# Attention and convolution block with gated feed-forward and final RMS norm

A Trainium2 kernel in Tile, and a series of changes to it. Each change is traced through the code, then its result is given.

The kernel runs one block over 1072 tokens (16 meta, 1024 prompt, 32 sample), with features on the 128 partitions and tokens in columns. Products with the projection weights split each fp32 operand into a high and a low float32r part and accumulate three matmuls in PSUM (as in `mm3`). `rms_steps` is a generator: TensorE sums squares per 128-token block into `ss`, VectorE and GpSimd form the inverse root in `stat`, ScalarE scales `ident` into `diag`, and TensorE broadcasts the factors into `R`. The final stage walks `ENDS`, adds the last of the three `CHUNKS` of the down projection to `X`, and runs `final` for one position while the next position's matmuls are issued. Tile's dependency tracking on tiles orders the engines, and manual scheduling regions fix the issue order on the engines they name.

## The inputs

The reference program's inputs, by name, type and shape:

~~~text
x_prompt: float32 [1, 1024, 1024]
x_sample: float32 [1, 32, 1024]
cache_k_meta: float32 [1, 1, 16, 2, 64]
cache_v_meta: float32 [1, 1, 16, 2, 64]
cache_k_win: float32 [1, 1, 128, 2, 64]
cache_v_win: float32 [1, 1, 128, 2, 64]
state_conv_a: float32 [1, 1, 30, 512]
state_conv_ffn: float32 [1, 1, 2, 2816]
meta_tokens: float32 [16, 1024]
rel_bias_table: float32 [32, 8]
norm_mix: float32 [1, 1024]
w_in: float32 [1, 1024, 1792]
conv_dw_w: float32 [1, 31, 512]
conv_dw_b: float32 [1, 512]
conv_ln_g: float32 [1, 512]
conv_ln_b: float32 [1, 512]
attn_sinks: float32 [1, 8]
w_out: float32 [1, 1024, 1024]
norm_ffn: float32 [1, 1024]
w_up: float32 [1, 1024, 5632]
ffn_dw_w: float32 [1, 3, 2816]
ffn_dw_b: float32 [1, 2816]
w_down: float32 [1, 2816, 1024]
norm_final: float32 [1024]
~~~

## The kernel

This version passes the check below. Parts that the changes do not touch are left out, as marked.

~~~python
import math
import numpy as np
import concourse.bacc as bacc
import concourse.bass as bass
import concourse.tile as tile
from concourse import mybir
from concourse.bass_utils import run_bass_kernel_spmd
F32 = mybir.dt.float32
F32R = mybir.dt.float32r
AF = mybir.ActivationFunctionType
ALU = mybir.AluOpType
PSUM = bass.MemoryType.PSUM
DRAM = bass.MemoryType.DRAM
P = 128
D = 1024
KD = D // P
NMETA = 16
SEQ = 1024
NPR = NMETA + SEQ
NS = 32
T = NPR + NS
CHUNK = 64
NCH = SEQ // CHUNK
DCONV = 512
NCV = DCONV // P
CW = 31
DFF = 2816
NF = DFF // P
GF = 2
NG = NF // GF
FW = 3
NB = 32
LINE = 384
REL0 = 271
EPS = 1e-6
HD = 64
TB = ((0, 336), (336, 384), (720, 352))
H0 = NMETA - 4
OB = ((H0, 336 - H0), (336, 384), (720, 352))
YB = ((NMETA, 320), (336, 384), (720, 352))
EXTW = CW - 1 + NPR + CW - 1 + NS
ACCW = EXTW - (CW - 1)
SOFF = NPR + CW - 1
AW = (336 - H0, 384, ACCW - 720)
NPB = 8
TGS = [3.0, 3.0, 1000.0, 1000.0]
TGW = [3.0, 5.0, 6.5, 3.5, 1000.0, 1000.0, 5.0, 1000.0, 1000.0, 1000.0, 3.5, 3.5, 1000.0, 1000.0, 1000.0, 1000.0, 1000.0, 1000.0, 3.0, 3.0, 1000.0, 1000.0, 1000.0, 1000.0, 1000.0, 1000.0, 7.0, 3.5, 3.5, 3.5]
TA = [2.01, 2.74, 5.63, 6.64, 4.22, 3.28, 2.42, 2.68, 2.08, 1.57, 2.08, 2.08, 3.18, 1.41, 2.1, 0.85, 4.71, 3.21, 5.98, 2.57]
TH = 5.9
WAYS = 2
BS = ((1, 0), (1, 1), (2, 0), (2, 1))
PF = 7
START = (((0, 0), (1, 0)), ((0, 1),), ((0, 2),), ((1, 1),), ((1, 2),))
WRM = 18
FS = 1
ENDN = 400
ENDS = ((NMETA + 256, ENDN), (NMETA + 656, ENDN), (NMETA, 256))
LNW = (4, 3, 9, 6, 11, 3, 11)
RS = (3, 4, 36)
WOC = (0, 2, 1, 3)
WLD = True
MANUAL = {mybir.EngineType.PE, mybir.EngineType.Activation}
MANEND = MANUAL | {mybir.EngineType.DVE}
SCA = [1, 3, 3, 3, 1, 1, 3, 2, 3, 3, 3, 1, 2, 3, 0, 1, 1, 3, 2, 2]
LN0 = 14
LNS = 21
FILL = [4, 6, 6, 2, 3, 3, 6, 1, 3, 3, 1, 4, 5, 0, 3, 6, 0, 3, 0, 3]
ORDER = [2, 3, 8, 9, 4, 5, 10, 11, 12, 13, 6, 7]
SEGS = (((0, 1, 2),), ((0, 1, 2),), ((0, 1, 2),), ((0,), (1,), (2,)))
CSD = ['12', '00']
AH = (1, 2, 1, 3, 5, 4, 5)
AG = (('00', '02'), ('h',), ('l',), ('10',), ('12',))
AT = (1, 8)
AT2 = 13
AFE = (0, 3, 18, 19)
GXW = FW - 1 + NPR + FW - 1 + NS
GOW = GXW - (FW - 1)
GS = NPR + FW - 1
MW = NMETA + 1
SEG = 3 * CHUNK
SCW = SEG + MW
KW = SEQ + MW * (-(-SEQ // SEG))
NPRE = 10
PNS = (266, 264)
PAT = (H0, H0 + 2 * 266)
TAT = (0, 266)
CHUNKS = ((0, 8), (8, 16), (16, 22))
NSUM = 1
RM = ((17, 23, 38), (33, 39, 43), (41, 46, 53))
VR = 16
BW = SEG + 2 * NMETA
SSW = 128 + NS + NMETA + 1
def _offsets(sizes):
    out, at = {}, 0
    for name, n in sizes:
        out[name] = (at, n)
        at += n
    return out, at
PRM, NPRM = _offsets([("g1", KD), ("g2", KD), ("g3", KD), ("cw", NCV * CW), ("cb", NCV), ("lg", NCV),
                      ("lb", NCV), ("fw", NF * FW), ("fb", NF), ("fst", NF * (FW - 1))])
def build():
    nc = bacc.Bacc("TRN2", target_bir_lowering=False, num_devices=1)
    def din(name, *shape):
        return nc.dram_tensor(name, shape, F32, kind="ExternalInput").ap()
    def dout(name, *shape):
        return nc.dram_tensor(name, shape, F32, kind="ExternalOutput").ap()
# ... lines 107 to 120 left out
    vmeta = din("vmeta", NMETA, P)
    yT = dout("yT", P, KD, T - NMETA)
    kmp = dout("kmp", P, NMETA)
    vmp = dout("vmp", P, NMETA)
# ... lines 125 to 131 left out
    with tile.TileContext(nc, schedule_with_timeline_sim=True) as tc:
        with tc.tile_pool(name="cons", bufs=1) as cp, tc.tile_pool(name="wp", bufs=2) as wp, \
                tc.tile_pool(name="xp", bufs=1) as xp, tc.tile_pool(name="dr", bufs=1, space=DRAM) as dp:
            body(nc, tc, cp, wp, xp, dp, locals())
    return nc
def body(nc, tc, cp, wp, xp, dp, io):
# ... lines 138 to 141 left out
    def pool(name, side):
        cm = tc.tile_pool(name=name, bufs=1, side=side, reuse_waits="tile")
        return cm, cm.__enter__()
    def close(cm):
        cm.__exit__(None, None, None)
    def new(pl, name, *shape, dt=F32):
        return pl.tile([P, *shape], dt, tag=name, name=name)
    prm = cp.tile([P, NPRM], F32, tag="prm", name="prm")
    ident = cp.tile([P, P], F32, tag="ident", name="ident")
    ones = cp.tile([P, P], F32, tag="ones", name="ones")
    stat = cp.tile([P, 48], F32, tag="stat", name="stat")
    stout = cp.tile([P, NF, 4], F32, tag="stout", name="stout")
    def pcol(name, i):
        o, _ = PRM[name]
        return prm[:, o + i:o + i + 1]
    nc.vector.memset(ones, 1.0)
    nc.vector.memset(stat, 1.0)
    mhalf = cp.tile([P, 4], F32, tag="mhalf", name="mhalf")
    nc.vector.memset(mhalf, -0.5)
    rbt = new(xp, "rb", T)
    rb = [rbt[:, t0:t0 + n] for t0, n in TB]
    cH, ph = pool("h", "right")
    HI, LO = [None] * 3, [None] * 3
    for z, name, b in ((HI, "hi", 0), (HI, "hi", 2), (LO, "lo", 2), (HI, "hi", 1), (LO, "lo", 1), (LO, "lo", 0)):
        z[b] = new(ph, f"{name}{b}", KD, TB[b][1], dt=F32R)
    cC, pc = pool("acc", "left")
    acc = new(pc, "acc", NCV, ACCW)
    cG, pg = pool("glu", "left")
    glu = new(pg, "glu", NCV, EXTW)
    def flat(v):
        return v.rearrange("p a b -> p (a b)")
    def wload(src, dma_lo=False, dst=None):
        raw = wp.tile([P, 1024], F32, tag="raw", name="raw")
        nc.sync.dma_start(raw, src)
        hi, lo = dst or (wp.tile([P, 1024], F32R, tag="whi", name="whi"),
                         wp.tile([P, 1024], F32R, tag="wlo", name="wlo"))
        nc.scalar.copy(hi, raw)
        if dma_lo:
            nc.scalar.activation(lo, raw, AF.Copy, scale=-1.0)
            nc.gpsimd.dma_start(lo, raw, accum_op=ALU.add)
        else:
            nc.vector.tensor_tensor(out=lo, in0=raw, in1=hi.bitcast(F32), op=ALU.subtract)
        return hi, lo
    def wraw(src):
        raw = wp.tile([P, 1024], F32, tag="raw", name="raw")
        nc.sync.dma_start(raw, src)
        return raw
    def wsplit(raw, dst=None, dve=False):
        hi, lo = dst or (wp.tile([P, 1024], F32R, tag="whi", name="whi"),
                         wp.tile([P, 1024], F32R, tag="wlo", name="wlo"))
        nc.scalar.copy(hi, raw)
        if dve:
            nc.vector.tensor_tensor(out=lo, in0=raw, in1=hi.bitcast(F32), op=ALU.subtract)
        else:
            nc.scalar.activation(lo, raw, AF.Copy, scale=-1.0)
            nc.gpsimd.dma_start(lo, raw, accum_op=ALU.add)
        return hi, lo
    def split(hi, lo, src):
        nc.scalar.copy(hi, src)
        nc.vector.tensor_tensor(out=lo, in0=src, in1=hi.bitcast(F32), op=ALU.subtract)
    def mm3(ps, ks, whi, wlo, xhi, xlo, first=True, last=True):
        n = len(ks)
        for i, k in enumerate(ks):
            nc.tensor.matmul(ps, whi(k), xhi(k), start=first and i == 0, stop=False)
            nc.tensor.matmul(ps, whi(k), xlo(k), start=False, stop=False)
            nc.tensor.matmul(ps, wlo(k), xhi(k), start=False, stop=last and i == n - 1)
    def rms_steps(sums, c, div, R):
        parts = sums if isinstance(sums, list) else [sums]
        n = parts[0].shape[-1]
        subs = list(range(0, n - P, P)) + [n - P]
        ns = len(subs)
        ss = R[:, 400:400 + ns]
        v, t, r = (stat[:, c + ns * i:c + ns * i + ns] for i in range(3))
        for i, at in enumerate(subs):
            for j, z in enumerate(parts):
                nc.tensor.matmul(ss[:, i:i + 1], z[:, at:at + P], ones[:, 0:1], start=j == 0, stop=j == len(parts) - 1)
        nc.vector.tensor_scalar(out=v, in0=ss, scalar1=1.0 / div, scalar2=EPS, op0=ALU.mult, op1=ALU.add)
        nc.gpsimd.tensor_tensor(out=r, in0=v, in1=mhalf[:, :ns], op=ALU.pow)
        nc.vector.scalar_tensor_tensor(out=t, in0=r, scalar=-0.5, in1=r, op0=ALU.mult, op1=ALU.mult)
        nc.vector.tensor_tensor(out=t, in0=t, in1=v, op=ALU.mult)
        nc.vector.scalar_tensor_tensor(out=r, in0=t, scalar=1.5, in1=r, op0=ALU.add, op1=ALU.mult)
        yield
        for i in range(ns):
            nc.scalar.activation(diag[i], ident, AF.Copy, scale=r[:, i:i + 1])
        yield
        for i, at in enumerate(subs):
            nc.tensor.matmul(R[:, at:at + P], ones, diag[i], start=True, stop=True)
        yield R[:, :n]
    def sq_sum(x, sums, sq, k, eng=None):
        if k == 0:
            nc.scalar.activation(sums, x, AF.Square)
            return
        nc.scalar.activation(sq, x, AF.Square)
        (eng or nc.vector).tensor_tensor(out=sums, in0=sums, in1=sq, op=ALU.add)
    def gsplit(hi, lo, x, g):
        nc.scalar.activation(hi, x, AF.Copy, scale=g)
        nc.vector.scalar_tensor_tensor(out=lo, in0=x, scalar=g, in1=hi.bitcast(F32), op0=ALU.mult, op1=ALU.subtract)
    diag = [cp.tile([P, P], F32, tag=f"diag{i}", name=f"diag{i}") for i in range(4)]
    cPS = tc.tile_pool(name="psA", bufs=1, space=PSUM, reuse_waits="tile")
    pa = cPS.__enter__()
    spots = []
    def mmt():
        if spots:
            return pa.tile([P, 512], F32, tag=spots[-1], name=spots.pop())
        return pa.tile([P, 512], F32, tag="mm", name="mm", bufs=3)
    cD, pd = pool("d1", "left")
    X = [new(pd, f"xs{b}", KD, n) for b, (t0, n) in enumerate(TB)]
    warm = pa.tile([P, 512], F32, tag="s2", name="warm", bufs=2)
    for i in range(WRM):
        nc.tensor.matmul(warm[:, 0:P], ones, ones, start=True, stop=True)
    nc.scalar.dma_start(prm, d.prm)
    for b, (t0, n) in enumerate(TB):
        if b == 0:
            pre = [[wp.tile([P, 1024], F32 if t == "raw" else F32R, tag=t, name=t) for t in ("raw", "whi", "wlo")]
# ... lines 256 to 267 left out
        for k in range(KD):
            gsplit(HI[b][:, k, :], LO[b][:, k, :], X[b][:, k, :], pcol("g1", k))
    rms1 = []
    def rms_first(b, parts):
        rms = rms_steps(parts, b * 9, D, pa.tile([P, 512], F32, tag="s2", name="R", bufs=2))
        for _ in range(2):
            next(rms)
            yield
        nc.scalar.copy(rb[b], next(rms))
        ready.append(b)
        yield
    for b, (t0, n) in enumerate(TB):
        parts = [acc[:, p, t0:t0 + n] for p in (1, 0)[:NSUM]]
        for k in range(KD):
            sq = pd.tile([P, 384], F32, tag="sqs", name="sq", bufs=6)[:, :n]
            sq_sum(X[b][:, k, :], parts[k % NSUM], sq, k // NSUM)
        rms1.append(rms_first(b, parts))
    close(cD)
    cA, pc_ = pool("ca", "left")
    CA = new(pc_, "ca", 4, T)
# ... lines 288 to 291 left out
    qm = new(pd, "qm", 4, NMETA)
    nc.gpsimd.memset(qm, 0.0)
    kT = new(pd, "kT", KW)
    vT = glu[:, 3, 0:KW]
# ... lines 296 to 309 left out
    def conv_taps(p, a0, a1, b):
        e, a = glu[:, p, :], acc[:, p, a0:a1]
        def tap(k):
            if k == 0:
                nc.vector.tensor_scalar(out=a, in0=e[:, a0:a1], scalar1=pcol("cw", p * CW), scalar2=pcol("cb", p),
                                        op0=ALU.mult, op1=ALU.add)
            else:
                nc.vector.scalar_tensor_tensor(out=a, in0=e[:, a0 + k:a1 + k], scalar=pcol("cw", p * CW + k),
                                               in1=a, op0=ALU.mult, op1=ALU.add)
        tapq.append([b, a1 - a0, tap, 0, p])
    def taps(us, behind=None):
        spare[0] += us
        with tc.high_priority(offset=-1000000):
            while tapq and spare[0] > 0:
                spare[1] = (spare[1] + 1) % min(WAYS, len(tapq))
                ch = tapq[spare[1]]
                if behind:
                    with tc.issue_after(behind):
                        ch[2](ch[3])
                else:
                    ch[2](ch[3])
                ch[3] += 1
# ... lines 332 to 336 left out
    def bias_setup():
# ... lines 338 to 344 left out
        line = pa.tile([P, 512], F32, tag="s2", name="line", bufs=2)
        nc.tensor.matmul(line[:8, :LINE], tabt, oht, start=True, stop=True)
        nc.scalar.copy(lsb[:8], line[:8, :LINE])
        ld = dp.tile([8, LINE], F32, tag="ld", name="ld")
        yield
        nc.sync.dma_start(ld, lsb[:8])
        def hankel(off, ap):
            return bass.AP(tensor=ld.tensor, offset=ld.offset + off, ap=ap)
        t2 = acc[:, 2, 0:4 * BW]
        braw = t2.rearrange("p (a b) -> p a b", a=4)
        for a in range(2):
            rs = slice(a * 64, a * 64 + 64)
            nc.sync.dma_start(braw[rs, :, 0:208], hankel(a * LINE + 64, [[1, 64], [2 * LINE, 4], [1, 208]]))
            nc.sync.dma_start(braw[rs, :, 208:BW], hankel(a * LINE, [[1, 64], [2 * LINE, 4], [1, NMETA]]))
# ... lines 359 to 362 left out
        def sink(off, ap):
            return bass.AP(tensor=d.snk.tensor, offset=d.snk.offset + off, ap=ap)
# ... lines 365 to 373 left out
        for h in range(2):
            nb = pa.tile([P, 512], F32, tag="s2", name="nb", bufs=2)
            nbv = nb[:, :2 * BW].rearrange("p (a b) -> p a b", a=2)
            nc.tensor.matmul(nb[:, :2 * BW], anti[0], t2[:, h * 2 * BW:h * 2 * BW + 2 * BW], start=True, stop=True)
            ts = slice(2 * h, 2 * h + 2)
            for i in range(3):
                m0 = i * CHUNK
# ... lines 381 to 387 left out
        sb = pa.tile([P, 512], F32, tag="s2", name="sb", bufs=2)
        nc.tensor.matmul(sb[:, :2 * SSW], anti[1], t3[:, :2 * SSW], start=True, stop=True)
        nc.scalar.copy(flat(bsm), sb[:, :2 * SSW])
        mb = pa.tile([P, 512], F32, tag="s2", name="mb", bufs=2)
        nc.tensor.matmul(mb[:, :16], anti[2], mraw, start=True, stop=True)
        nc.scalar.copy(bme[:, 0:16], mb[:, :16])
        for i in range(3):
            at = i * CHUNK + NMETA
            nc.vector.tensor_scalar(out=bt[i][:, :, at:at + 1], in0=skr[:, 0:4].unsqueeze(2), scalar1=-1.0,
                                    scalar2=None, op0=ALU.mult)
        nc.vector.tensor_scalar(out=bme[:, 16:17], in0=skr[:, 4:5], scalar1=-1.0, scalar2=None,
                                op0=ALU.mult)
    bias_steps = bias_setup()
    def glu_edges(p):
        nc.gpsimd.memset(glu[:, p, 0:CW - 1], 0.0)
        nc.gpsimd.dma_start(glu[:, p, CW - 1 + NPR:CW - 1 + NPR + CW - 1], d.cva[p])
    for p in (0, 1, 2):
        glu_edges(p)
    def pieces(b, base, soff, blocks=TB):
        t0, n = blocks[b]
        if b < 2:
            return [(0, n, base + t0)]
        return [(0, NPR - t0, base + t0), (NPR - t0, n, base + soff)]
    def kv_pieces(b):
        t0, n = TB[b]
        out = [(0, NMETA, 0)] if b == 0 else []
        f, e = max(t0 - NMETA, 0), min(t0 + n - NMETA, SEQ)
        while f < e:
            g = min(e, (f // SEG + 1) * SEG)
            out.append((f + NMETA - t0, g + NMETA - t0, f + MW * (f // SEG + 1)))
            f = g
        return out
    slot = [0]
    def in_mm(b, w, lead=0):
# ... lines 422 to 424 left out
        for k in range(KD):
            mm3(ps, [k], lambda k: hv[:, k, :], lambda k: lv[:, k, :], lambda k: HI[b][:, k, lead:],
                lambda k: LO[b][:, k, lead:], k == 0, k == KD - 1)
            for g, at in zip(rms1, RM):
                if slot[0] in at:
                    next(g)
            slot[0] += 1
            yield ps
    def lead(c, b):
        return H0 if c >= 10 and b == 0 else 0
    def in_evac(c, b, ps):
        t0, n = TB[b]
        r = rb[b]
        if c < 8:
            p = c // 2
            for lo_, hi_, o in pieces(b, CW - 1, SOFF):
                g = glu[:, p, o:o + hi_ - lo_]
                rs = r[:, lo_:hi_]
                if c % 2 == 0:
                    gate.append(nc.vector.tensor_tensor(out=g, in0=ps[:, lo_:hi_], in1=rs, op=ALU.mult))
                    if c in ORDER[:NPRE] or c == 0:
                        nc.scalar.activation(g, g, AF.Sigmoid)
                        defer.append((g, rs))
                else:
                    gate.append(nc.vector.tensor_tensor(out=g, in0=ps[:, lo_:hi_], in1=g, op=ALU.mult))
        elif c < 10:
            z = (kT, vT)[c - 8]
            for lo_, hi_, o in kv_pieces(b):
                gate.append(nc.vector.tensor_tensor(out=z[:, o:o + hi_ - lo_], in0=ps[:, lo_:hi_], in1=r[:, lo_:hi_],
                                                    op=ALU.mult))
            if b == 0:
                for i in range(1, 6):
                    nc.gpsimd.tensor_copy(z[:, i * SCW:i * SCW + NMETA], z[:, 0:NMETA])
                nc.gpsimd.memset(z[:, NMETA::SCW], 0.0)
            if b == 2:
                zs = (ksx[:, 128:160], vsx)[c - 8]
                nc.vector.tensor_tensor(out=zs, in0=ps[:, n - NS:n], in1=r[:, n - NS:n], op=ALU.mult)
        else:
            q = c - 10
            def qput(dst, a, e, shape=None):
                i0, i1 = ps[:, a - lead(c, b):e - lead(c, b)], r[:, a:e]
                if shape:
                    i0, i1 = (z.rearrange("p (c i) -> p c i", i=shape) for z in (i0, i1))
                gate.append(nc.vector.scalar_tensor_tensor(out=dst, in0=i0, scalar=-0.125, in1=i1, op0=ALU.mult,
                                                           op1=ALU.mult))
            at = 0
            if b == 0:
                qput(qm[:, q, H0:], H0, NMETA)
                at = NMETA
            c0, cn = ((0, 5), (5, 6), (11, 5))[b]
            qput(qp[:, q // 2, c0:c0 + cn, q % 2, :], at, at + cn * CHUNK, CHUNK)
            if b == 2:
                qput(qs[:, q, :], n - NS, n)
    def gate_all(p):
        for a, n in ((CW - 1, NPR), (CW - 1 + SOFF, NS)):
            nc.scalar.activation(glu[:, p, a:a + n], glu[:, p, a:a + n], AF.Sigmoid)
        for b in range(3):
            for lo_, hi_, o in pieces(b, CW - 1, SOFF):
                g = glu[:, p, o:o + hi_ - lo_]
                defer.append((g, rb[b][:, lo_:hi_]))
    def taps_of(p, b):
        for seg in SEGS[p]:
            if seg[-1] == b:
                conv_taps(p, OB[seg[0]][0], OB[b][0] + AW[b], seg[0])
        if b == 2:
            nc.sync.dma_start(d.cap[p], glu[:, p, NPR:NPR + CW - 1])
            nc.sync.dma_start(d.cas[p], glu[:, p, EXTW - CW + 1:EXTW])
    pend, ready = [], []
    defer, gate = [], []
    def undefer():
        while defer:
            g, rs = defer.pop(0)
            nc.vector.tensor_tensor(out=g, in0=g, in1=rs, op=ALU.mult)
# ... lines 498 to 508 left out
    def in_group(c, b, w, us=0.0):
        for ps in in_mm(b, w, lead(c, b)):
            pass
        flush()
        taps(us, gate[-1].ins if gate else None)
        pend.append((c, b, ps))
    def win(c):
        return d.win[c].rearrange("p a b -> p (a b)")
    def window(c):
        n = MW + CHUNK * min(c + 1, 3)
        if c < 2:
            return 0, n
        f = CHUNK * (c - 2)
        return f + MW * (f // SEG + (c % 3 != 2)), n
    def v_rows():
        vt = pa.tile([P, 512], F32, tag="s2", name="vt", bufs=2)
# ... lines 525 to 527 left out
        for dst, off, cs in ((va, 0, [[0]] + [range(i, min(i + 4, NCH)) for i in range(1, NCH, 4)]),
                             (vb, 128, [[1]] + [range(i, min(i + 4, NCH)) for i in range(2, NCH, 4)])):
            for cc in cs:
                vt = pa.tile([P, 512], F32, tag="s2", name="vt", bufs=2)
# ... lines 532 to 554 left out
    def fetch():
        if wsrc:
            raws.append(wraw(wsrc.pop(0)))
    def take(dst=None, dve=False):
        return wsplit(raws.pop(0), dst, dve)
# ... lines 560 to 610 left out
    def softmax_exp(qs_, m, half):
        for i in range(2 * half, min(2 * half + 2, len(qs_))):
            nc.scalar.activation(qs_[i], qs_[i], AF.Exp, bias=m[0][:, i:i + 1], scale=-1.0,
                                 accum_out=m[1][:, i:i + 1])
    def softmax_b(qs_, m, sca):
        nu = len(qs_)
        nc.vector.reciprocal(m[2][:, 0:nu], m[1][:, 0:nu])
        for i, q in enumerate(qs_):
            if i < nu - sca:
                nc.vector.tensor_scalar(out=q, in0=q, scalar1=m[2][:, i:i + 1], scalar2=None, op0=ALU.mult)
            else:
                nc.scalar.activation(q, q, AF.Copy, scale=m[2][:, i:i + 1])
    def score_tile():
        return pa.tile([P, 2, 256], F32, tag="s2", name="S", bufs=2)
    def o_tile():
        return pa.tile([P, 512], F32, tag="o", name="o", bufs=1)
    pts = [pa.tile([P, 2, 256], F32, tag=f"pt{i}", name=f"pt{i}") for i in range(2)]
# ... lines 628 to 630 left out
        def __init__(self, c):
            self.c, self.tok = c, NMETA + c * CHUNK
            self.at, self.n = window(c)
            self.m = min(128, self.n)
            self.bt = bt[2 - c % 3]
# ... lines 636 to 644 left out
        def soft_a(self):
            if 3 <= self.c <= 5:
                m0 = CHUNK * (2 - self.c % 3)
                nc.vector.tensor_copy(self.bt[:, :, m0:m0 + NMETA], mv)
            self.q = softmax_a(self.S)
        def exps(self, half):
            softmax_exp(*self.q, half)
        def soft_b(self, sca):
            softmax_b(*self.q, sca)
        def trans(self):
            m, n = self.m, self.n
            for i, q in enumerate(self.q[0]):
                pt, j = pts[i // 2], i % 2
                nc.tensor.transpose(pt[:m, 0, j * 128:j * 128 + 128], q[:, 0:m], ident)
                if n > m:
                    nc.tensor.transpose(pt[:n - m, 1, j * 128:j * 128 + 128], q[:, m:n], ident)
        def probs(self):
            for kv in range(2):
                if self.n > 128:
                    nc.scalar.copy(ptb[kv], pts[kv])
                else:
                    nc.scalar.copy(ptb[kv][:, 0, :], pts[kv][:, 0, :])
# ... lines 667 to 677 left out
        def keep(self, t=None, n=64):
            nc.scalar.copy(CA[:, :, self.tok:self.tok + n],
                           self.o[:, :4 * n].rearrange("p (a b) -> p a b", a=4))
    class Meta(Chunk):
        def __init__(self):
            self.tok = 0
        def scores(self):
            S2 = score_tile()
            for kv in range(2):
                ks = slice(kv * 64, kv * 64 + 64)
                nc.tensor.matmul(S2[ks, 0, :17], flat(qm[ks]), kT[ks, 0:MW], start=True, stop=True)
            self.S = [(S2[:, 0, :17], bme)]
        def soft_a(self):
            self.q = softmax_a(self.S)
        def trans(self):
            nc.tensor.transpose(pts[0][:16, 0, 0:128], self.q[0][0][:, 0:16], ident)
        def probs(self):
            nc.scalar.copy(ptb[0][:16, 0, 0:128], pts[0][:16, 0, 0:128])
        def outs(self):
            self.o = o_tile()
            for kv in range(2):
                ks = slice(kv * 64, kv * 64 + 64)
                nc.tensor.matmul(self.o[ks, :64], va[:16, 0, ks], ptb[0][:16, 0, kv * 64:kv * 64 + 64], start=True,
                                 stop=True)
        def keep(self):
            Chunk.keep(self, n=NMETA)
    class Sample(Meta):
        def __init__(self):
            self.tok = NPR
        def scores(self):
            self.S = []
            for kv in range(2):
                ks = slice(kv * 64, kv * 64 + 64)
                S2 = flat(score_tile())
                nc.tensor.matmul(S2[:, :SSW], flat(qs[ks]), ksx[ks, :], start=True, stop=True)
                self.S.append((S2[:, :SSW], bsm[:, kv, :]))
        def trans(self):
            for kv, q in enumerate(self.q[0]):
                nc.tensor.transpose(pts[1][:, 0, kv * 128:kv * 128 + 128], q[:, 0:128], ident)
                nc.tensor.transpose(pts[1][:48, 1, kv * 128:kv * 128 + 128], q[:, 128:176], ident)
        def probs(self):
            nc.scalar.copy(ptb[1], pts[1])
# ... lines 720 to 729 left out
        def keep(self):
            Chunk.keep(self, n=NS)
# ... lines 732 to 758 left out
    def after_glu():
# ... lines 760 to 762 left out
        X = [new(px, f"x{b}", KD, n) for b, (t0, n) in enumerate(OB)]
# ... lines 764 to 767 left out
        for step in AG:
            for op in step:
                if op == "h":
                    raw = raws.pop(0)
                    hi, lo = (wp.tile([P, 1024], F32R, tag=t, name=t) for t in ("whi", "wlo"))
# ... lines 773 to 784 left out
    def halves(w):
        hv, lv = (z.rearrange("p (m a b) -> p m a b", m=2, a=4) for z in w)
        return [(hv[:, i], lv[:, i]) for i in range(2)]
    def ah_mm(m2, i, b):
        hi, lo = woav[m2][i]
        ps = mmt()[:, :OB[b][1]]
        for k in range(4):
            mm3(ps, [k], lambda k: hi[:, k, :], lambda k: lo[:, k, :], lambda k: CAH[b][:, k, :],
                lambda k: CAL[b][:, k, :], k == 0, k == 3)
            yield ps
    def ah_add(m2, i, b, ps):
        m, (t0, n) = 2 * m2 + i, OB[b]
        nc.scalar.copy(X[b][:, m, :], ps)
        if i == 1:
            nc.gpsimd.dma_start(X[b][:, m - 1:m + 1, :], d.xT[:, m - 1:m + 1, t0:t0 + n], accum_op=ALU.add)
# ... lines 800 to 856 left out
    def ln(b):
# ... lines 858 to 881 left out
        R = next(rms)
# ... lines 883 to 909 left out
    def open_cv():
        nonlocal cG
        close(cG)
        cG, pd = pool("d3", "left")
        for b, (t0, n) in enumerate(OB):
            CVH.append(new(pd, f"cvh{b}", 4, n, dt=F32R))
            CVL.append(new(pd, f"cvl{b}", 4, n, dt=F32R))
        for m in range(2):
            wres.append((new(pd, f"wrh{m}", 1024, dt=F32R), new(pd, f"wrl{m}", 1024, dt=F32R)))
# ... lines 919 to 946 left out
    BH = new(ph, "bh", KD, T - H0, dt=F32R)
    BL = new(ph, "bl", KD, T - H0, dt=F32R)
    rbg = new(ph, "rbg", GXW)
    nc.gpsimd.memset(rbg[:, GS:GS + 2], 1.0)
    xd = dp.tile([P, KD, T - H0], F32, tag="xd", name="xd")
    yd = dp.tile([NF, P, T], F32, tag="yd", name="yd")
    def conv_half(b, rms):
        t0, n = OB[b]
        at = t0 - H0
# ... lines 956 to 971 left out
    def rms2(b, pl, tag):
        R = pl.tile([P, 512], F32, tag=tag, name="R", bufs=2)
        rms = rms_steps(rb[b][:, :OB[b][1]], (b % 2) * 9, D, R)
        for _ in range(2):
            next(rms)
            yield
        z = next(rms)
        for lo_, hi_, o in pieces(b, FW - 1, GS, OB):
            nc.scalar.copy(rbg[:, o:o + hi_ - lo_], z[:, lo_:hi_])
        yield
# ... lines 982 to 989 left out
    THI = [new(pt_, f"th{p}", 3, 4, n, dt=F32R) for p, n in enumerate(PNS)]
    TLO = [new(pt_, f"tl{p}", 3, 4, n, dt=F32R) for p, n in enumerate(PNS)]
# ... lines 992 to 997 left out
    with tc.tile_pool(name="psB", bufs=1, space=PSUM, reuse_waits="tile") as pf:
        def mmt():
            return pf.tile([P, 512], F32, tag="mm", name="mm", bufs=6)
# ... lines 1001 to 1004 left out
        def rows_of(f):
            return rows1 if f > 1 and f % 2 == 0 else rows0
        free = []
        def hilo(hi, lo, raw):
            nc.scalar.copy(hi, raw)
            nc.vector.tensor_tensor(out=lo, in0=raw, in1=hi.bitcast(F32), op=ALU.subtract)
        def kv(z):
            return z.rearrange("p (a b) -> p a b", b=P)
        def up_src(f, u):
            return d.wup[f, u].rearrange("p a b -> p (a b)")
# ... lines 1015 to 1017 left out
        def w_plain(f, u, hi, lo):
            raw = wraw(up_src(f, u))
            hilo(hi, lo, raw)
            ups[f, u] = kv(hi), kv(lo)
        def w_forms(f):
# ... lines 1023 to 1029 left out
            A, B = slice(0, 512), slice(512, 1024)
            nc.scalar.copy(hg, g)
            tt_(out=s[:, A], in0=u[:, A], in1=u[:, B], op=ALU.add)
            tt_(out=s[:, B], in0=s[:, A], in1=g[:, A], op=ALU.subtract)
            tt_(out=u[:, A], in0=g[:, A], in1=u[:, A], op=ALU.subtract)
# ... lines 1035 to 1064 left out
        def product(ps, q, p, f, first):
            hi, lo = ups[f].prod[q]
            for j in range(4):
                xh, xl = moving(q, p, j)
                for w, x, i in ((hi, xh, 0), (hi, xl, 1), (lo, xh, 2)):
                    nc.tensor.matmul(ps, w[:, j, :], x, start=first and j + i == 0, stop=j == 3 and i == 2,
                                     skip_group_check=True)
        def x_cols(k, a, n):
            out = []
            for b, (t0, w) in enumerate(OB):
                lo_, hi_ = max(a, t0), min(a + n, t0 + w)
                if lo_ < hi_:
                    out.append((lo_ - a, hi_ - a, X[b][:, k, lo_ - t0:hi_ - t0]))
            return out
        def t_stage(p):
# ... lines 1080 to 1083 left out
            for j in range(4):
                h = hraw[j % 2]
                for i, k in enumerate((j, 4 + j)):
                    for lo_, hi_, src in x_cols(k, PAT[p], 2 * n):
                        nc.scalar.activation(h[:, 2 * i * n + lo_:2 * i * n + hi_], src, AF.Copy, scale=pcol("g2", k))
                b11, b12, b21, b22 = (h[:, i * n:i * n + n] for i in range(4))
                tt_(out=tr[:, 0], in0=b12, in1=b11, op=ALU.subtract)
# ... lines 1091 to 1095 left out
        def t4_stage(p):
            n = PNS[p]
            b = PAT[p] - H0 + n
            hilo(BH[:, 0:4, b:b + n], BL[:, 0:4, b:b + n], t4s[p][:, 0:4 * n].rearrange("p (a b) -> p a b", a=4))
        def g_at(tok):
            return tok + FW - 1
        def g_pieces(a, n):
            if a + n <= NPR:
                return [(0, n, a + FW - 1)]
            return [(0, NPR - a, a + FW - 1), (NPR - a, n, GS + FW - 1)]
        def gate_start(f):
            nc.gpsimd.tensor_copy(rows_of(f)[0][:, GS:GS + 2], fst[:, f, :])
        def gate_done(f):
            G, Tm, _ = rows_of(f)
            nc.vector.tensor_tensor(out=G[:, NMETA:], in0=G[:, NMETA:], in1=rbg[:, NMETA:], op=ALU.mult)
            nc.gpsimd.tensor_copy(stout[:, f, 0:2], G[:, NPR:NPR + 2])
            nc.gpsimd.tensor_copy(stout[:, f, 2:4], G[:, GXW - 2:GXW])
            nc.vector.tensor_scalar(out=Tm[:, NMETA:], in0=G[:, NMETA:GOW], scalar1=pcol("fw", f * FW),
                                    scalar2=pcol("fb", f), op0=ALU.mult, op1=ALU.add)
            for k in range(1, FW):
                nc.vector.scalar_tensor_tensor(out=Tm[:, NMETA:], in0=G[:, NMETA + k:k + GOW],
                                               scalar=pcol("fw", f * FW + k), in1=Tm[:, NMETA:],
                                               op0=ALU.mult, op1=ALU.add)
            nc.scalar.activation(Tm[:, NMETA:], Tm[:, NMETA:], AF.Silu)
            nc.vector.tensor_tensor(out=Tm[:, NMETA:], in0=Tm[:, NMETA:], in1=rbg[:, NMETA + FW - 1:], op=ALU.mult)
        def y_done(f):
            _, Tm, Y = rows_of(f)
            nc.vector.tensor_tensor(out=Y[:, NMETA:NPR], in0=Y[:, NMETA:NPR], in1=Tm[:, NMETA:NPR], op=ALU.mult)
            nc.vector.tensor_tensor(out=Y[:, NPR:T], in0=Y[:, NPR:T], in1=Tm[:, GS:GOW], op=ALU.mult)
            nc.sync.dma_start(yd[f][:, NMETA:T], Y[:, NMETA:T])
        def evac(f, p, what, ps):
            G, _, Y = rows_of(f)
# ... lines 1128 to 1131 left out
            gb = [(lo_, hi_, G[:, o:o + hi_ - lo_]) for lo_, hi_, o in g_pieces(b0, n)]
            add = nc.vector.tensor_tensor
            if what == 1:
                nc.scalar.copy(ga, ps)
            elif what == 2:
                add(out=ga, in0=ga, in1=ps, op=ALU.add)
            elif what == 5:
                nc.scalar.copy(yb, ps)
            elif what == 6:
                for lo_, hi_, z in gb:
                    nc.scalar.copy(z, ps[:, lo_:hi_])
            elif what == 7:
                add(out=yb, in0=yb, in1=ps, op=ALU.add)
            elif what == 3:
                for lo_, hi_, z in gb:
                    add(out=z, in0=z, in1=ps[:, lo_:hi_], op=ALU.add)
            else:
                nc.scalar.copy(ya, ps)
        BANK = {1: 0, 6: 0, 7: 0, 4: 0, 5: 1, 3: 1, 2: 2}
        SEQ_ = (1, 5, 6, 2, 7, 3, 4)
        FIRST = (1, 5, 2)
# ... lines 1153 to 1168 left out
        region.__enter__()
        last_rms = rms2(2, pf, "nm")
        def group(f, u, p, c):
            n = PNS[p]
# ... lines 1173 to 1177 left out
            G, _, Y = rows_of(f)
            if u:
                nc.scalar.copy(Y[:, a:a + n], ps)
            else:
                for lo_, hi_, o in g_pieces(a, n):
                    nc.scalar.copy(G[:, o:o + hi_ - lo_], ps[:, lo_:hi_])
        plain = [wp.tile([P, 1024], F32R, tag=t, name=t) for t in ("whi", "wlo", "whi", "wlo")]
# ... lines 1185 to 1203 left out
        for i, (u, p, c) in enumerate(((0, 1, 0), (0, 1, 1), (1, 1, 0), (1, 1, 1), (0, 0, 0), (0, 0, 1), (1, 0, 0), (1, 0, 1))):
            group(1, u, p, c)
            if i == 3:
# ... lines 1207 to 1211 left out
                free += [wp.tile([P, 1024], F32R, tag="raw", name="rawr") for _ in range(2)]
# ... lines 1213 to 1224 left out
        def rows(z, n):
            z = z.rearrange("p a b c -> p (a b c)") if len(z.shape) == 4 else flat(z) if len(z.shape) == 3 else z
            w = T - H0 if n == KD else ny
            return [z[:, i * w:i * w + ny] for i in range(n)]
        trow = [(h, l) for p in range(2) for h, l in zip(rows(THI[p], 3), rows(TLO[p], 3))]
        trow = [trow[i] for i in (0, 3, 1, 4, 2, 5)]
        sr = rows(sl, 4)
        yrow = trow + [(sr[0], sr[1]), (sr[2], sr[3])] + list(zip(rows(BH, KD), rows(BL, KD))) + trow
        first = [xf[1][:, 0:ny], xf[1][:, ny:2 * ny], xf[2][:, 0:ny], xf[2][:, ny:2 * ny], rbt[:, 0:ny]]
        first += first[:3]
        later = [gx0[:, 0:ny], rbt[:, 0:ny]]
        def y_load(f):
            raw = first[f] if f < CHUNKS[0][1] else later[f % 2]
            nc.sync.dma_start(raw, yd[f][:, NMETA:T])
            hilo(*yrow[f], raw)
# ... lines 1240 to 1244 left out
        nscr = [0]
        def scr(n):
            nscr[0] += 1
            return scrs[nscr[0] % len(scrs)][:, :n]
        dn = [0]
        def d_load(ci, m):
            f0, f1 = CHUNKS[ci]
            w = (f1 - f0) * P
            if ci == 2 and m:
                hi, lo = last_w[m]
            else:
                hi, lo = dring[dn[0] % 2]
                dn[0] += 1
            raw = wp.tile([P, 1024], F32, tag="raw", name="raw")
            nc.sync.dma_start(raw[:, :w], d.wdn[m, :, f0:f1, :].rearrange("p a b -> p (a b)"))
            hilo(hi[:, :w], lo[:, :w], raw[:, :w])
            return kv(hi[:, :w]), kv(lo[:, :w])
        def d_mm(ps, ci, w, t0, n):
            f0, f1 = CHUNKS[ci]
            at = t0 - NMETA
            mm3(ps, range(f1 - f0), lambda k: w[0][:, k, :], lambda k: w[1][:, k, :],
                lambda k: yrow[f0 + k][0][:, at:at + n], lambda k: yrow[f0 + k][1][:, at:at + n])
        def XY(b, m):
            return X[b][:, m, YB[b][0] - OB[b][0]:]
        AFTER = {(5, 1): (0, 1), (6, 1): (2, 3), (7, 1): (4, 5), (3, 1): (6, 7)}
        wn = []
        for f in range(2, NF):
            steps = [(q, p) for q in SEQ_ for p in range(2)]
            forms = w_forms(f + 1) if f + 1 < NF else None
            for i, _ in enumerate(up_strassen(f, steps)):
                if forms and i % 2:
                    next(forms, None)
# ... lines 1277 to 1280 left out
                        wn.append(d_load(0, 0))
            for _ in forms or ():
                pass
        ends = {}
        order = [(ci, m) for ci in range(3) for m in range(KD)]
        for i, (ci, m) in enumerate(order[:2 * KD]):
            w = wn.pop(0)
            wn.append(d_load(*order[i + 1]))
            if ci and m > 4 and m < 7:
                ends[m - 4] = d_load(2, m - 4)
            for b in (1, 2, 0):
                ps = mmt()[:, :YB[b][1]]
                d_mm(ps, ci, w, *YB[b])
                if ci == 0:
                    nc.scalar.copy(XY(b, m), ps)
                    if m % 2:
                        t0, n = YB[b]
                        nc.gpsimd.dma_start(X[b][:, m - 1:m + 1, t0 - OB[b][0]:], xd[:, m - 1:m + 1, t0 - H0:t0 - H0 + n],
                                            accum_op=ALU.add)
                else:
                    nc.vector.tensor_tensor(out=XY(b, m), in0=XY(b, m), in1=ps, op=ALU.add)
            if ci == 0:
                y_load(CHUNKS[1][0] + m)
            elif m < 6:
                y_load(CHUNKS[2][0] + m)
        region.__exit__(None, None, None)
        def final(pos, parts):
            t0, n = ENDS[pos]
            rms = rms_steps(parts, (pos % 2) * 12, D, pf.tile([P, 512], F32, tag="nm", name="R", bufs=2))
            for _ in range(2):
                next(rms)
                yield
            R = next(rms)
            yield
            w = 2 if pos + 1 < len(ENDS) else 1
            for k in range(KD):
                for lo_, hi_, x in x_cols(k, t0, n):
                    nc.vector.scalar_tensor_tensor(out=x, in0=x, scalar=pcol("g3", k), in1=R[:, lo_:hi_],
                                                   op0=ALU.mult, op1=ALU.mult)
                if (k + 1) % w == 0:
                    for lo_, hi_, x in x_cols(slice(k + 1 - w, k + 1), t0, n):
                        nc.sync.dma_start(d.yT[:, k + 1 - w:k + 1, t0 - NMETA + lo_:t0 - NMETA + hi_], x)
                if k % 2:
                    yield
        scrs = [z[:, i:i + ENDN] for z in (rbg, gx0) for i in (0, ENDN)]
        fin = None
        region = tc.manual_schedule(engines=MANEND)
        region.__enter__()
        ends[0] = wn[0]
        ends[3] = d_load(2, 3)
        for pos, (t0, n) in enumerate(ENDS):
            last = pos + 1 == len(ENDS)
            for m in range(KD):
                if not pos and m + 4 < KD:
                    ends[m + 4] = d_load(2, m + 4)
                ps = mmt()[:, :n]
                d_mm(ps, 2, ends[m], t0, n)
                if m == 0:
                    parts = [rbt[:, t0:t0 + n]]
                to = parts[0] if m == 0 else scr(n)
                for lo_, hi_, x in x_cols(m, t0, n):
                    nc.vector.tensor_tensor(out=x, in0=x, in1=ps[:, lo_:hi_], op=ALU.add)
                    nc.scalar.activation(to[:, lo_:hi_], x, AF.Square)
                if 0 < m < KD - last:
                    nc.gpsimd.tensor_tensor(out=parts[0], in0=parts[0], in1=to, op=ALU.add)
                elif m:
                    parts.append(to)
                if pos and m >= FS:
                    next(fin, None)
            for _ in fin or ():
                pass
            fin = final(pos, parts)
        for _ in fin:
            pass
        region.__exit__(None, None, None)
        nc.gpsimd.dma_start(d.cfo, stout)
        close(cR)
        close(cT)
        close(cH)
        close(cX)
def _buckets():
    rel = np.arange(LINE, dtype=np.int32) - REL0
    nb = NB // 2
    me = nb // 2
    n = np.abs(rel)
    nf = np.maximum(n, 1).astype(np.float32)
    big = me + (np.log(nf / np.float32(me)) / np.float32(math.log(256 / me)) * np.float32(nb - me)).astype(np.int32)
    big = np.minimum(big, nb - 1)
    return np.where(rel > 0, nb, 0) + np.where(n < me, n, big)
# ... lines 1370 to 1380 left out
def kernel(x_prompt, x_sample, cache_k_meta, cache_v_meta, cache_k_win, cache_v_win, state_conv_a, state_conv_ffn,
           meta_tokens, rel_bias_table, norm_mix, w_in, conv_dw_w, conv_dw_b, conv_ln_g, conv_ln_b, attn_sinks, w_out,
           norm_ffn, w_up, ffn_dw_w, ffn_dw_b, w_down, norm_final):
    def f(a):
        return np.asarray(a, dtype=np.float32)
# ... lines 1386 to 1405 left out
    def fm(a, n):
        return f(a).reshape(n, P).T
# ... lines 1408 to 1422 left out
    r = run_bass_kernel_spmd(build(), [ins], core_ids=[0]).results[0]
    y = r["yT"].transpose(2, 1, 0).reshape(T - NMETA, D)
    def kvs(a):
        return c(a).reshape(1, 1, a.shape[0], 2, HD)
    def cv(a):
        return c(a.transpose(2, 0, 1).reshape(1, 1, CW - 1, DCONV))
    def cf(a):
        return c(a.transpose(2, 1, 0).reshape(1, 1, FW - 1, DFF))
# ... lines 1431 to 1434 left out
~~~

## The check

Each version is built for the chip and then run in the instruction-level simulator with its race detector on. The run must end, and the outputs must be finite and agree with the reference within bounds. A version can fail by a data race (a PSUM bank conflict among them), a semaphore race, a deadlock, NaN or inf, wrong values, a read of memory that it has not written, or a refusal by the build. The simulator fills memory that was never written with NaN and refuses most reads of bytes that still belong to an earlier tile. Tile gives a tile its slot at its first write; tiles of one tag take their slots in the order in which the code first writes them, while other ready work may be reordered; a deadlock over slots is found when the kernel is built.

## Change 1, to the kernel above

~~~diff
--- before.py
+++ after.py
@@ -53,8 +53,7 @@
 START = (((0, 0), (1, 0)), ((0, 1),), ((0, 2),), ((1, 1),), ((1, 2),))
 WRM = 18
 FS = 1
-ENDN = 400
-ENDS = ((NMETA + 256, ENDN), (NMETA + 656, ENDN), (NMETA, 256))
+ENDS = ((1, 0, 384), (2, 0, 352), (0, 0, 192), (0, 192, 128))
 LNW = (4, 3, 9, 6, 11, 3, 11)
 RS = (3, 4, 36)
 WOC = (0, 2, 1, 3)
@@ -156,7 +155,7 @@
         return prm[:, o + i:o + i + 1]
     nc.vector.memset(ones, 1.0)
     nc.vector.memset(stat, 1.0)
-    mhalf = cp.tile([P, 4], F32, tag="mhalf", name="mhalf")
+    mhalf = cp.tile([P, 3], F32, tag="mhalf", name="mhalf")
     nc.vector.memset(mhalf, -0.5)
     rbt = new(xp, "rb", T)
     rb = [rbt[:, t0:t0 + n] for t0, n in TB]
@@ -221,7 +220,7 @@
         nc.vector.tensor_tensor(out=t, in0=t, in1=v, op=ALU.mult)
         nc.vector.scalar_tensor_tensor(out=r, in0=t, scalar=1.5, in1=r, op0=ALU.add, op1=ALU.mult)
         yield
-        for i in range(ns):
+        for i in range(len(subs)):
             nc.scalar.activation(diag[i], ident, AF.Copy, scale=r[:, i:i + 1])
         yield
         for i, at in enumerate(subs):
@@ -236,7 +235,7 @@
     def gsplit(hi, lo, x, g):
         nc.scalar.activation(hi, x, AF.Copy, scale=g)
         nc.vector.scalar_tensor_tensor(out=lo, in0=x, scalar=g, in1=hi.bitcast(F32), op0=ALU.mult, op1=ALU.subtract)
-    diag = [cp.tile([P, P], F32, tag=f"diag{i}", name=f"diag{i}") for i in range(4)]
+    diag = [cp.tile([P, P], F32, tag=f"diag{i}", name=f"diag{i}") for i in range(3)]
     cPS = tc.tile_pool(name="psA", bufs=1, space=PSUM, reuse_waits="tile")
     pa = cPS.__enter__()
     spots = []
@@ -1259,9 +1258,9 @@
             nc.sync.dma_start(raw[:, :w], d.wdn[m, :, f0:f1, :].rearrange("p a b -> p (a b)"))
             hilo(hi[:, :w], lo[:, :w], raw[:, :w])
             return kv(hi[:, :w]), kv(lo[:, :w])
-        def d_mm(ps, ci, w, t0, n):
+        def d_mm(ps, ci, w, b, o, n):
             f0, f1 = CHUNKS[ci]
-            at = t0 - NMETA
+            at = YB[b][0] - NMETA + o
             mm3(ps, range(f1 - f0), lambda k: w[0][:, k, :], lambda k: w[1][:, k, :],
                 lambda k: yrow[f0 + k][0][:, at:at + n], lambda k: yrow[f0 + k][1][:, at:at + n])
         def XY(b, m):
@@ -1290,7 +1289,7 @@
                 ends[m - 4] = d_load(2, m - 4)
             for b in (1, 2, 0):
                 ps = mmt()[:, :YB[b][1]]
-                d_mm(ps, ci, w, *YB[b])
+                d_mm(ps, ci, w, b, 0, YB[b][1])
                 if ci == 0:
                     nc.scalar.copy(XY(b, m), ps)
                     if m % 2:
@@ -1304,47 +1303,48 @@
             elif m < 6:
                 y_load(CHUNKS[2][0] + m)
         region.__exit__(None, None, None)
+        def EX(pos, k):
+            b, o, n = ENDS[pos]
+            return X[b][:, k, YB[b][0] - OB[b][0] + o:][:, :, :n] if isinstance(k, slice) else XY(b, k)[:, o:o + n]
         def final(pos, parts):
-            t0, n = ENDS[pos]
-            rms = rms_steps(parts, (pos % 2) * 12, D, pf.tile([P, 512], F32, tag="nm", name="R", bufs=2))
+            b, o, n = ENDS[pos]
+            t0 = YB[b][0] + o
+            rms = rms_steps(parts, 27 + (pos % 2) * 9, D, pf.tile([P, 512], F32, tag="nm", name="R", bufs=2))
             for _ in range(2):
                 next(rms)
                 yield
             R = next(rms)
             yield
-            w = 2 if pos + 1 < len(ENDS) else 1
+            w = 2 if pos + 1 < len(ENDS) else 4
             for k in range(KD):
-                for lo_, hi_, x in x_cols(k, t0, n):
-                    nc.vector.scalar_tensor_tensor(out=x, in0=x, scalar=pcol("g3", k), in1=R[:, lo_:hi_],
-                                                   op0=ALU.mult, op1=ALU.mult)
+                nc.vector.scalar_tensor_tensor(out=EX(pos, k), in0=EX(pos, k), scalar=pcol("g3", k), in1=R,
+                                               op0=ALU.mult, op1=ALU.mult)
                 if (k + 1) % w == 0:
-                    for lo_, hi_, x in x_cols(slice(k + 1 - w, k + 1), t0, n):
-                        nc.sync.dma_start(d.yT[:, k + 1 - w:k + 1, t0 - NMETA + lo_:t0 - NMETA + hi_], x)
+                    nc.sync.dma_start(d.yT[:, k + 1 - w:k + 1, t0 - NMETA:t0 - NMETA + n],
+                                      EX(pos, slice(k + 1 - w, k + 1)))
                 if k % 2:
                     yield
-        scrs = [z[:, i:i + ENDN] for z in (rbg, gx0) for i in (0, ENDN)]
+        scrs = [z[:, i:i + 384] for z in (rbg, gx0) for i in (0, 384)]
         fin = None
         region = tc.manual_schedule(engines=MANEND)
         region.__enter__()
         ends[0] = wn[0]
         ends[3] = d_load(2, 3)
-        for pos, (t0, n) in enumerate(ENDS):
+        for pos, (b, o, n) in enumerate(ENDS):
             last = pos + 1 == len(ENDS)
             for m in range(KD):
                 if not pos and m + 4 < KD:
                     ends[m + 4] = d_load(2, m + 4)
                 ps = mmt()[:, :n]
-                d_mm(ps, 2, ends[m], t0, n)
+                d_mm(ps, 2, ends[m], b, o, n)
+                nc.vector.tensor_tensor(out=EX(pos, m), in0=EX(pos, m), in1=ps, op=ALU.add)
                 if m == 0:
-                    parts = [rbt[:, t0:t0 + n]]
-                to = parts[0] if m == 0 else scr(n)
-                for lo_, hi_, x in x_cols(m, t0, n):
-                    nc.vector.tensor_tensor(out=x, in0=x, in1=ps[:, lo_:hi_], op=ALU.add)
-                    nc.scalar.activation(to[:, lo_:hi_], x, AF.Square)
-                if 0 < m < KD - last:
-                    nc.gpsimd.tensor_tensor(out=parts[0], in0=parts[0], in1=to, op=ALU.add)
-                elif m:
-                    parts.append(to)
+                    parts = [rb[b][:, o:o + n]]
+                if m + last < KD:
+                    sq_sum(EX(pos, m), parts[0], scr(n), m, nc.gpsimd)
+                else:
+                    parts.append(scr(n))
+                    nc.scalar.activation(parts[-1], EX(pos, m), AF.Square)
                 if pos and m >= FS:
                     next(fin, None)
             for _ in fin or ():
~~~

The final stage now walks `ENDS` as pieces of the `YB` blocks, reached through `EX`, and `mhalf`, `diag` and the stat columns are sized for three sub-blocks. Two things are to be checked: whether every `rms_steps` call yields at most three entries in `subs`, and whether the `EX`, `rb[b]` and `d_mm` slices of the pieces address the same tokens and cover each output column once.

`rms_steps` still builds `subs = list(range(0, n - P, P)) + [n - P]`. The new widths give 0, 128, 256 for 384; 0, 128, 224 for 352; 0, 64 for 192; and 0 alone for 128. `rms_first` passes the `TB` widths 336, 384 and 352, and `rms2` the `OB` widths 324, 384 and 352, three entries each. `ln(b)`, partly left out, takes one block, and no block in `TB`, `OB` or `AW` is wider than 384, so a call there needs no fourth entry. Three `mhalf` columns and three `diag` tiles suffice, and `final` stays in `stat` columns 27 to 44 of 48.

`EX` starts at `YB[b][0] - OB[b][0] + o`: 4 + o in block 0, whose tile begins at token 12, and o elsewhere. `d_mm` starts at `YB[b][0] - NMETA + o` in rows that `y_load` fills from token 16. Both mean token `YB[b][0] + o`.

In this stage `rb[b][:, o:o + n]` holds only sums of squares, column for column with the piece, in disjoint `rbt` ranges 336–719, 720–1071, 0–191 and 192–319. The stores cover `yT` columns 320–703, 704–1055, 0–191 and 192–319: all 1056, once each.

Verdict: it passes the check.

Result: the version passed the check.

## Change 2, to the kernel above

~~~diff
--- before.py
+++ after.py
@@ -208,20 +208,19 @@
     def rms_steps(sums, c, div, R):
         parts = sums if isinstance(sums, list) else [sums]
         n = parts[0].shape[-1]
-        subs = list(range(0, n - P, P)) + [n - P]
-        ns = len(subs)
-        ss = R[:, 400:400 + ns]
-        v, t, r = (stat[:, c + ns * i:c + ns * i + ns] for i in range(3))
+        subs = (0, P, n - P) if n > 2 * P else (0, n - P) if n > P else (0,)
+        ss = R[:, 400:400 + len(subs)]
+        v, t, r = (stat[:, c + 3 * i:c + 3 * i + len(subs)] for i in range(3))
         for i, at in enumerate(subs):
             for j, z in enumerate(parts):
                 nc.tensor.matmul(ss[:, i:i + 1], z[:, at:at + P], ones[:, 0:1], start=j == 0, stop=j == len(parts) - 1)
         nc.vector.tensor_scalar(out=v, in0=ss, scalar1=1.0 / div, scalar2=EPS, op0=ALU.mult, op1=ALU.add)
-        nc.gpsimd.tensor_tensor(out=r, in0=v, in1=mhalf[:, :ns], op=ALU.pow)
+        nc.gpsimd.tensor_tensor(out=r, in0=v, in1=mhalf[:, :len(subs)], op=ALU.pow)
         nc.vector.scalar_tensor_tensor(out=t, in0=r, scalar=-0.5, in1=r, op0=ALU.mult, op1=ALU.mult)
         nc.vector.tensor_tensor(out=t, in0=t, in1=v, op=ALU.mult)
         nc.vector.scalar_tensor_tensor(out=r, in0=t, scalar=1.5, in1=r, op0=ALU.add, op1=ALU.mult)
         yield
-        for i in range(ns):
+        for i in range(len(subs)):
             nc.scalar.activation(diag[i], ident, AF.Copy, scale=r[:, i:i + 1])
         yield
         for i, at in enumerate(subs):
@@ -236,7 +235,7 @@
     def gsplit(hi, lo, x, g):
         nc.scalar.activation(hi, x, AF.Copy, scale=g)
         nc.vector.scalar_tensor_tensor(out=lo, in0=x, scalar=g, in1=hi.bitcast(F32), op0=ALU.mult, op1=ALU.subtract)
-    diag = [cp.tile([P, P], F32, tag=f"diag{i}", name=f"diag{i}") for i in range(4)]
+    diag = [cp.tile([P, P], F32, tag=f"diag{i}", name=f"diag{i}") for i in range(3)]
     cPS = tc.tile_pool(name="psA", bufs=1, space=PSUM, reuse_waits="tile")
     pa = cPS.__enter__()
     spots = []
@@ -1306,7 +1305,7 @@
         region.__exit__(None, None, None)
         def final(pos, parts):
             t0, n = ENDS[pos]
-            rms = rms_steps(parts, (pos % 2) * 12, D, pf.tile([P, 512], F32, tag="nm", name="R", bufs=2))
+            rms = rms_steps(parts, 27 + (pos % 2) * 9, D, pf.tile([P, 512], F32, tag="nm", name="R", bufs=2))
             for _ in range(2):
                 next(rms)
                 yield
~~~

`rms_steps` now picks at most three offsets for `subs`, `diag` shrinks to three tiles, and `final` takes its `stat` columns from 27 upward. Two things are to be checked: whether the `stat` columns of `final` stay inside the 48 allocated, and whether the blocks at `subs` write every column of `R` that `final` reads at the widths in `ENDS`.

`final` passes `27 + (pos % 2) * 9`, so `c` is 27 or 36, and `r` begins at `c + 6`. With at most three entries in `subs` the last column is 36 + 8 = 44, inside the 48 of `stat`. Three `diag` tiles match three entries.

`ENDS` still holds widths 400, 400 and 256. For 400, `subs` is (0, 128, 272). Each `nc.tensor.matmul(R[:, at:at + P], ones, diag[i], start=True, stop=True)` writes 128 columns, so TensorE fills 0–255 and 272–399, and `ss` fills 400–402. Columns 256–271 have no writer. At position 0, `x_cols` cuts tokens 272–671 at 336: VectorE first reads `R[:, 0:64]`, then `R[:, 64:400]`, across the gap.

`psB` takes six `mm` and two `nm` banks, all eight that the Trainium skill's PSUM page counts, and `psA` had filled the same eight, `pt0` and `pt1` among them. The gap's bytes still belong to an earlier tile, and the read is refused. A chip would scale tokens 528–543 by stale data.

Verdict: it reads memory that it has not written, or goes out of bounds.

Result: the version read memory that it had not written, or went out of bounds.

~~~text
RuntimeError: Attempt to read data for psum tensor R_10226 (id: 366) accessed memory that's potentially conflicting with
  - pt1_1667 (line 626, 
~~~

## Change 3, to the kernel above

~~~diff
--- before.py
+++ after.py
@@ -221,7 +221,7 @@
         nc.vector.tensor_tensor(out=t, in0=t, in1=v, op=ALU.mult)
         nc.vector.scalar_tensor_tensor(out=r, in0=t, scalar=1.5, in1=r, op0=ALU.add, op1=ALU.mult)
         yield
-        for i in range(ns):
+        for i in range(len(subs)):
             nc.scalar.activation(diag[i], ident, AF.Copy, scale=r[:, i:i + 1])
         yield
         for i, at in enumerate(subs):
@@ -1306,7 +1306,7 @@
         region.__exit__(None, None, None)
         def final(pos, parts):
             t0, n = ENDS[pos]
-            rms = rms_steps(parts, (pos % 2) * 12, D, pf.tile([P, 512], F32, tag="nm", name="R", bufs=2))
+            rms = rms_steps(parts, 27 + (pos % 2) * 9, D, pf.tile([P, 512], F32, tag="nm", name="R", bufs=2))
             for _ in range(2):
                 next(rms)
                 yield
~~~

The `diag` loop now counts with `len(subs)` instead of `ns`, and `final` bases its `stat` columns at 27 with a stride of 9 between alternating positions. Two things are to be checked: whether `v`, `t` and `r` at base 36 fit in the 48 columns of `stat`, and whether one position's `r` is fully read before the next position's `v` overwrites shared columns.

`ns` is `len(subs)`, so the loop over `diag` keeps its trip count: four at width 400, against four `diag` tiles and four `mhalf` columns. At position 1, `c` is 36 and the slices are four wide: `v` 36–39, `t` 40–43, `r` 44–47. The last one ends on column 47, exactly the end of the 48 in `stat`.

At position 0, `c` is 27, so `r` occupies 35–38 and shares 36–38 with position 1's `v`. `final(0)` has seven yields: two in its first loop, one after `R = next(rms)`, four for odd `k`. Position 1's loop advances it for `m` from 1 to 7, and `for _ in fin or ():` exhausts it before `fin = final(pos, parts)` creates the next generator, which first runs at position 2. The ScalarE reads of `r` into `diag` are thus traced before the VectorE write of `v`, and Tile's tracking on `stat` makes that write wait for them. Position 2, width 256, uses 27–32, clear of position 1's 36–47.

Verdict: it passes the check.

Result: the version passed the check.

## Change 4, on top of change 3

~~~diff
--- before.py
+++ after.py
@@ -156,7 +156,7 @@
         return prm[:, o + i:o + i + 1]
     nc.vector.memset(ones, 1.0)
     nc.vector.memset(stat, 1.0)
-    mhalf = cp.tile([P, 4], F32, tag="mhalf", name="mhalf")
+    mhalf = cp.tile([P, 3], F32, tag="mhalf", name="mhalf")
     nc.vector.memset(mhalf, -0.5)
     rbt = new(xp, "rb", T)
     rb = [rbt[:, t0:t0 + n] for t0, n in TB]
@@ -208,15 +208,14 @@
     def rms_steps(sums, c, div, R):
         parts = sums if isinstance(sums, list) else [sums]
         n = parts[0].shape[-1]
-        subs = list(range(0, n - P, P)) + [n - P]
-        ns = len(subs)
-        ss = R[:, 400:400 + ns]
-        v, t, r = (stat[:, c + ns * i:c + ns * i + ns] for i in range(3))
+        subs = (0, P, n - P) if n > 2 * P else (0, n - P) if n > P else (0,)
+        ss = R[:, 400:400 + len(subs)]
+        v, t, r = (stat[:, c + 3 * i:c + 3 * i + len(subs)] for i in range(3))
         for i, at in enumerate(subs):
             for j, z in enumerate(parts):
                 nc.tensor.matmul(ss[:, i:i + 1], z[:, at:at + P], ones[:, 0:1], start=j == 0, stop=j == len(parts) - 1)
         nc.vector.tensor_scalar(out=v, in0=ss, scalar1=1.0 / div, scalar2=EPS, op0=ALU.mult, op1=ALU.add)
-        nc.gpsimd.tensor_tensor(out=r, in0=v, in1=mhalf[:, :ns], op=ALU.pow)
+        nc.gpsimd.tensor_tensor(out=r, in0=v, in1=mhalf[:, :len(subs)], op=ALU.pow)
         nc.vector.scalar_tensor_tensor(out=t, in0=r, scalar=-0.5, in1=r, op0=ALU.mult, op1=ALU.mult)
         nc.vector.tensor_tensor(out=t, in0=t, in1=v, op=ALU.mult)
         nc.vector.scalar_tensor_tensor(out=r, in0=t, scalar=1.5, in1=r, op0=ALU.add, op1=ALU.mult)
~~~

`rms_steps` now chooses `subs` from three fixed patterns, spaces its `stat` slices by three, and reads `mhalf`, which narrows to three columns. Two things are to be checked: whether the blocks at `subs` fill every column of `R[:, :n]` for each width in `ENDS`, and whether `mhalf` and the `v`, `t`, `r` slices are wide enough for `len(subs)` in every call.

`ENDS` is ((272, 400), (672, 400), (16, 256)). Width 256 is not above `2 * P`, so it gives (0, 128), which fills its columns. Width 400 gives (0, 128, 272). The closing matmuls of `rms_steps` each write 128 columns from `at`, which makes 0–127, 128–255 and 272–399; the `ss` sums sit at 400–402. Sixteen columns, 256–271, receive nothing.

`yield R[:, :n]` still hands out all 400. At position 0 `final` multiplies piece by piece: `x_cols` returns columns 0–63 from block 0 and 64–399 from block 1, and the second `scalar_tensor_tensor` reads the sixteen. `R` is a `psB` tile in a bank that `psA` tiles such as `pts` used before. This `R` has not written those bytes, so they still belong to an earlier tile and the simulator refuses the read. On a chip tokens 528–543, and 928–943 at position 1, would get a stale factor.

The second place holds: `len(subs)` is at most three, `mhalf` has three columns, and the slices end at 36 + 8 = 44.

Verdict: it reads memory that it has not written, or goes out of bounds.

Result: the version read memory that it had not written, or went out of bounds.

~~~text
RuntimeError: Attempt to read data for psum tensor R_10227 (id: 366) accessed memory that's potentially conflicting with
  - pt1_1668 (line 626, 
~~~
